# A change to a kernel

A Trainium2 kernel in Tile. Each change is traced through the code before it is run; then its result is given, and at the end why.

## The inputs

From the reference program:

~~~python
D_MODEL = 1024
BATCH = 1
SEQ = 1024
DEPTH = 1
GRID_W = 64
N_HEADS_A = 8
HEAD_DIM = 64
W_ATTN = N_HEADS_A * HEAD_DIM
WIN_H = 8
WIN_W = 16
N_BLOCKS_B = 8
BLOCK_W = 64
W_LRU = N_BLOCKS_B * BLOCK_W
CONV_W = 4
C_LRU = 8.0
SPLITS = (W_ATTN, W_ATTN, W_ATTN, W_ATTN, W_LRU, W_LRU, D_MODEL, D_MODEL)
D_IN = sum(SPLITS)
ALPHA = (2 * DEPTH) ** 0.25
BETA = (8 * DEPTH) ** -0.25
LN_EPS = 1e-5
kernel_name = "hybrid_natten_rglru_deepnorm_encoder"
_drawn_inputs = setup_inputs
def setup_inputs(seed: int = 0) -> dict:
    key = jax.random.key(seed)
    ks = jax.random.split(key, 16)
    f32 = jnp.float32
    D = D_MODEL
    x = jax.random.normal(ks[0], (BATCH, SEQ, D), f32)
    emb_ln_g = 1.0 + 0.01 * jax.random.normal(ks[1], (D,), f32)
    emb_ln_b = 0.01 * jax.random.normal(ks[2], (D,), f32)
    w_in = jax.random.normal(ks[3], (DEPTH, D, D_IN), f32) * D ** -0.5
    rpb = 0.1 * jax.random.normal(ks[4], (DEPTH, N_HEADS_A, 2 * WIN_H - 1, 2 * WIN_W - 1), f32)
    conv_w = jax.random.normal(ks[5], (DEPTH, CONV_W, W_LRU), f32) * CONV_W ** -0.5
    conv_b = 0.01 * jax.random.normal(ks[6], (DEPTH, W_LRU), f32)
    lru_gate_w = jax.random.normal(ks[7], (DEPTH, 2, 2, N_BLOCKS_B, BLOCK_W, BLOCK_W), f32) * BLOCK_W ** -0.5
    lru_gate_b = 0.01 * jax.random.normal(ks[8], (DEPTH, 2, 2, N_BLOCKS_B, BLOCK_W), f32)
    a_c = jax.random.uniform(ks[9], (DEPTH, 2, W_LRU), f32, 0.9, 0.999)
    a_base = a_c ** (1.0 / C_LRU)
    lru_lambda = jnp.log(a_base) - jnp.log1p(-a_base)
    w_branch_attn = jax.random.normal(ks[10], (DEPTH, W_ATTN, D), f32) * (W_ATTN ** -0.5) * BETA
    w_branch_lru = jax.random.normal(ks[11], (DEPTH, W_LRU, D), f32) * (W_LRU ** -0.5) * BETA
    b_merge = 0.01 * jax.random.normal(ks[12], (DEPTH, 2, D), f32)
    w_out = jax.random.normal(ks[13], (DEPTH, D, D), f32) * (D ** -0.5) * BETA
    ln_g = 1.0 + 0.01 * jax.random.normal(ks[14], (DEPTH, D), f32)
    ln_b = 0.01 * jax.random.normal(ks[15], (DEPTH, D), f32)
    return {"x": x, "emb_ln_g": emb_ln_g, "emb_ln_b": emb_ln_b, "w_in": w_in, "rpb": rpb,
            "conv_w": conv_w, "conv_b": conv_b, "lru_gate_w": lru_gate_w, "lru_gate_b": lru_gate_b,
            "lru_lambda": lru_lambda, "w_branch_attn": w_branch_attn, "w_branch_lru": w_branch_lru,
            "b_merge": b_merge, "w_out": w_out, "ln_g": ln_g, "ln_b": ln_b}
def setup_inputs(seed=0):
    import zlib
    import numpy as np
    out = dict(_drawn_inputs(seed))
    spreads = {}
    factors = {'emb_ln_g': 5.257,
     'emb_ln_b': 4.091,
     'rpb': 8.0,
     'conv_b': 5.943,
     'lru_gate_b': 64.0,
     'w_branch_attn': 3.997,
     'b_merge': 35.963,
     'ln_g': 33.115,
     'ln_b': 32.956}
    for name, (base, spread) in spreads.items():
        noise = np.random.default_rng([zlib.crc32(name.encode()), seed]).standard_normal(out[name].shape)
        drawn = base * np.exp(spread * noise) if base else spread * noise
        out[name] = __import__('jax').numpy.asarray(drawn.astype(out[name].dtype))
    for name, factor in factors.items():
        out[name] = (out[name] * factor).astype(out[name].dtype)
    return out
~~~

## The kernel

This version passes the check below. Parts that the changes do not touch are left out, as marked.

~~~python
import itertools
import math
from contextlib import ExitStack
import concourse.bass as bass
import concourse.tile as tile
from concourse import mybir
from concourse._compat import with_exitstack
from concourse.masks import make_identity
F32 = mybir.dt.float32
F32R = mybir.dt.float32r
AF = mybir.ActivationFunctionType
ALU = mybir.AluOpType
P = 128
S = 1024
D = 1024
NK = D // P
H = 8
DH = 64
GR, GC = 16, 64
NT = S // P
HALF = 512
ALPHA = 2.0 ** 0.25
EPS = 1e-5
TWICE = 4.0
C_LRU = 8.0
N_PAIR = 17
WARM = 18, 4, 6
CONV_AT = (14, 31, 52, 73)
# ... lines 29 to 35 stand in the diff
BLOCKS = (1, 0, 6, 4, 3, 2, 5, 7)
SCORES = (0, 1, 2, 5, 6, 7, 3, 4)
PV_LAG = 3
FILL = (16, 20, 20, 20, 20, 20, 20, 20, 12)
BIAS_W = 7 * P
SM_CW, SM_CB, SM_GB, SM_LAM, SM_BM, SM_LN, SM_N = 0, 16, 20, 36, 44, 60, 76
HALVES = ((slice(0, 64), slice(64, P)), (slice(64, P), slice(0, 64)))
TILES = [(slice(0, GR), slice(8 * i, 8 * i + 8)) for i in range(NT)]
def near(t):
    return range(max(t - 1, 0), min(t + 2, NT))
def tiled(ap, n):
    return ap[:, n * HALF:(n + 1) * HALF].rearrange("p (j r c) -> p j r c", r=GR, c=8)
def gridded(ap, n):
    return ap.rearrange("p (r j c) -> p j r c", r=GR, c=8)[:, 4 * n:4 * n + 4]
@with_exitstack
def encoder_kernel(ctx, tc, x, xt, gb1, gb, w_qk, w_v, w_s, w_ba, w_bb, w_gate, smalls, bias, w_out, out):
    nc = tc.nc
    V, A, G, PE, SP = nc.vector, nc.scalar, nc.gpsimd, nc.tensor, nc.sync
    def pool(name, side="left", **kw):
        return tc.alloc_tile_pool(name=name, bufs=1, side=side, reuse_waits="tile", **kw)
    ps0 = tc.alloc_tile_pool(name="ps0", bufs=4, space=bass.MemoryType.PSUM, reuse_waits="tile")
    psg = tc.alloc_tile_pool(name="psg", bufs=1, space=bass.MemoryType.PSUM, reuse_waits="tile")
    banks = [ps0]
    dram = tc.alloc_tile_pool(name="dram", bufs=1, space=bass.MemoryType.DRAM)
    cst = pool("cst")
    hb = pool("hb")
    wsp = pool("wsp")
    hts = [pool(f"ht{c}") for c in (4, 3, 1, 2)]
    hb12 = pool("hb12", "right")
    turns = []
    places = itertools.chain((0, 1, 2, 3, 0, 1, 3, 0, 3, 2, 1, 3, 2, 0, 1), itertools.cycle((2, 3, 0, 1)))
    def bank(name):
        if turns:
            return banks[0].tile([P, HALF], F32, tag=next(turns[0]), bufs=2, name=name)
        if banks[0] is ps0:
            return ps0.tile([P, HALF], F32, tag=f"b{next(places)}", bufs=1, name=name)
        return banks[0].tile([P, HALF], F32, tag="bank", name=name)
    h_d = dram.tile([NT, P, D], F32, name="h_d")
    v_d = dram.tile([4, P, NT, 4 * DH], F32, name="v_d")
    q_d = dram.tile([H // 2, P, 2, S], F32, name="q_d")
    k_d = dram.tile([H // 2, P, 2, S], F32, name="k_d")
    rs_d = dram.tile([H, NT, P], F32, name="rs_d")
    za_d = dram.tile([4, P, S], F32, name="za_d")
    zb_d = dram.tile([4, P, S], F32, name="zb_d")
# ... lines 80 to 95 stand in the diff
                for c in "hl"]
    B11 = pair(hb, [P, 4, HALF], "b11")
    B21 = pair(hb, [P, 4, HALF], "b21")
    B22 = pair(hb, [P, 4, HALF], "b22")
    B12 = pair(hb12, [P, 4, HALF], "b12")
    blocks = [[B11, B12], [B21, B22]]
    def lo_of(eng, lo, full, hi):
        eng.tensor_tensor(lo, full, hi.bitcast(F32), ALU.subtract)
    def mm3(o, ops, quantum=None, first=True, last=True):
        prods = [p for (lh, ll), (rh, rl) in ops for p in ((lh, rh), (ll, rh), (lh, rl))]
        for i, (a, b) in enumerate(prods):
            PE.matmul(o, a, b, start=first and i == 0, stop=last and i == len(prods) - 1,
                      skip_group_check=not (first and last))
            if quantum and i % quantum == quantum - 1:
                yield
    def run(gen):
        for _ in gen:
            pass
    OPS = ("a11", "a12", "s2", "s1", "s3", "s4", "a22")
    INTO = dict(s2="a11", s3="a11", a22="a11", s4="s1")
    wpl = pool("wpl", "right")
    ln = pool("ln", "right")
    order = tc.manual_schedule(engines={V.engine, A.engine, G.engine, SP.engine})
    order.__enter__()
    v_tags = [f"w{o}{c}" for o in OPS for c in "hl"] + ["a11", "a22"]
    wv = [[wsp.tile([P, HALF], F32R, tag=t, bufs=2 if t == "a22" else 1, name=f"wv{c}{k}")
           for k, t in enumerate(v_tags[8 * c:8 * c + 8])] for c in range(2)]
    gb_t = [[wsp.tile([P, HALF], F32, tag=f"s{2 * z + c + 1}", name=f"gb{z}{c}") for c in range(2)] for z in range(2)]
# ... lines 124 to 133 left out
    def qk_hi(m):
        qk_w[m] = pair(wpl, [P, NK, P], f"wqk{m}", tag="w", bufs=2)
        A.copy(qk_w[m][0][:], qk_s[m][:])
    def qk_lo(m):
        hi, lo = qk_w[m]
        lo_of(G, lo[:], qk_s.pop(m)[:], hi[:])
# ... lines 140 to 150 left out
    def load_wv(c):
        for part in ((0,), (1,)) if c == 0 else ((0, 1),):
            k = 2 * (c % 2) + part[0]
            SP.dma_start(wvs[c // 2][:, k:k + len(part), :], w_v[c][:, part[0]:part[-1] + 1])
    def wv_hi(k):
        A.copy(wv[0][k][:], wvs[k // 4][:, k % 4, :])
    def wv_lo(k):
        lo_of(G, wv[1][k][:], wvs[k // 4][:, k % 4, :], wv[0][k][:])
    def warm_up(n):
        for _ in range(n):
            PE.matmul(clock[:, :P], zero[:], zero[:], start=True, stop=True)
    gps = [[psg.tile([P, HALF], F32, name=f"gps{z}{c}") for c in range(2)] for z in range(2)]
    halves = [slice(c * HALF, (c + 1) * HALF) for c in range(2)]
    def gb_spread(z, c):
        for k in range(4):
            r = 8 * z + 4 * c + k
            PE.transpose(gps[z][c][:, k * P:(k + 1) * P], gb_col[:, r:r + 1].to_broadcast([P, P]), ident[:])
    def gb_copy(z, c):
        A.copy(gb_t[z][c][:], gps[z][c][:])
    def ln_stats(i):
        st, mv, e = (ln.tile([P, n], F32, tag=f"ln{n}{c}", bufs=2, name=f"ln{i}{c}")
                     for n, c in ((12, "t"), (2, "m"), (4, "e")))
        sts[i] = st, mv, e[:, 3:4], e[:, 0:3]
        sd, ve = sts[i][2:]
        for c in range(2):
            V.bn_stats(st[:, 6 * c:6 * c + 6], xs[i][:, halves[c]])
        V.bn_aggr(mv[:], st[:].rearrange("p (c s) -> p c s", c=2))
# ... lines 178 to 184 stand in the diff
    def ln_rstd(i):
        st, mv, sd, ve = sts[i]
        V.reciprocal(sd, sd)
        V.tensor_scalar(ve[:, 1:2], sd, sd, ve[:, 0:1], ALU.mult, ALU.mult)
        V.tensor_scalar(sd, ve[:, 1:2], 1.5, sd, ALU.add, ALU.mult)
    def ln_v(i, c):
        z, (st, mv, sd, ve), sl = xs[i], sts[i], halves[c]
        V.scalar_tensor_tensor(z[:, sl], z[:, sl], mv[:, 0:1], gps[0][c][:], ALU.subtract, ALU.mult)
        if c == 0:
            ln_rstd(i)
        V.scalar_tensor_tensor(z[:, sl], z[:, sl], sd, gps[1][c][:], ALU.mult, ALU.add)
    def ln_scale(i):
        z, (st, mv, sd, ve) = xs[i], sts[i]
        ln_rstd(i)
        V.tensor_scalar(ve[:, 2:3], mv[:, 0:1], -1.0, sd, ALU.mult, ALU.mult)
        A.activation(z[:], z[:], AF.Identity, bias=ve[:, 2:3], scale=sd)
    def ln_g(i):
        z = xs[i]
        for c in range(2):
            for w, op in enumerate((ALU.mult, ALU.add)):
                G.tensor_tensor(z[:, halves[c]], z[:, halves[c]], gb_t[w][c][:], op)
    def keep(i):
        SP.dma_start(h_d[i], xs[i][:])
    xts, bcs, bcp, both_xt = {}, {}, {}, [None]
    def load_xt(i):
        pl, tag = {4: (hts[3], "ht2h"), 5: (hts[0], "ht4h"), 7: (hts[0], "ht4l")}.get(i, (None, None))
        if pl:
# ... lines 212 to 217 left out
    def sts_rest(i):
        ln_rstd(i)
        st, mv, sd, ve = sts[i]
        V.tensor_scalar(kept[:, 2 * i - 8:2 * i - 7], mv[:, 0:1], -1.0, sd, ALU.mult, ALU.mult)
        V.tensor_copy(kept[:, 2 * i - 7:2 * i - 6], sd)
# ... lines 223 to 226 left out
    def spread_copy(i):
        bcs[i] = wsp.tile([P, 1, P], F32, tag=f"s{i - 3}", name=f"bc{i}")
        A.copy(bcs[i][:, 0], bcp[i][:, P:2 * P])
    def centred(i):
        for kk in range(2):
            t = xts[i][:, 4 * kk:4 * kk + 4, :]
            V.tensor_tensor(t, t, bcp[i][:, :P].unsqueeze(1).to_broadcast([P, 4, P]), ALU.subtract)
            G.tensor_tensor(t, t, bcs[i][:].to_broadcast([P, 4, P]), ALU.mult)
    def affine(i, *kks):
        for kk in kks or BOTH:
            tps[i, kk] = pst.tile([P, HALF], F32, tag="bank", name=f"tp{i}_{kk}")
            for k4 in range(4):
                k = 4 * kk + k4
                g, b = (sm[:, SM_LN + 8 * z + k:SM_LN + 8 * z + k + 1] for z in range(2))
                A.activation(tps[i, kk][:, k4 * P:(k4 + 1) * P], xts[i][:, k, :], AF.Identity, bias=b, scale=g)
            turn_hi(i, kk)
            if kk == 0:
                tag = ("a22", "a21", "a12", "a22")[i - 4]
                tt[i, 3] = wsp.tile([P, 4, P], F32, tag=tag, bufs=2 if tag == "a22" else 1, name=f"t3_{i}")[:]
                A.copy(tt[i, 3], tp4(i, 0))
# ... lines 247 to 252 left out
        for k4 in range(4):
            k = 4 * kk + k4
            PE.transpose(tp[:, k4 * P:(k4 + 1) * P], xs[i][:, k * P:(k + 1) * P], ident[:])
    def ti(i):
        return slice((i % 4) * P, (i % 4 + 1) * P)
    def tp4(i, kk):
        return tps[i, kk][:].rearrange("p (k t) -> p k t", k=4)
    def turn_hi(i, kk):
        A.copy(blocks[kk][i // 4][0][:, :, ti(i)], tp4(i, kk))
    def turn_lo(i, kk):
        hi, lo = blocks[kk][i // 4]
        lo_of(V, lo[:, :, ti(i)], tp4(i, kk), hi[:, :, ti(i)])
    Ts = {}
    tt = {}
    def f(t, i):
        return t[:, :, ti(i)].bitcast(F32)
    def t_full(i):
        t12 = ln.tile([P, 2, 4, P], F32, tag="x", bufs=5, name=f"t12_{i}")
        tt[i, 1], tt[i, 2] = t12[:, 0], t12[:, 1]
        t1, t2, t3 = (tt[i, c] for c in (1, 2, 3))
        u0, u1 = tp4(i, 0), tp4(i, 1)
        V.tensor_tensor(t1, u0, f(B11[0], i), ALU.subtract)
        V.tensor_tensor(t1, t1, f(B11[1], i), ALU.subtract)
        V.tensor_tensor(t2, u1, t1, ALU.subtract)
        V.tensor_tensor(t3, u1, t3, ALU.subtract)
    def t_last(i):
        t4 = tt[i, 4] = tt[i, 2]
        V.tensor_tensor(t4, f(B21[0], i), t4, ALU.subtract)
# ... lines 281 to 287 stand in the diff
    vos, vn = {}, {}
    def v_part(i, kind, ks):
        if i not in vos:
            vos[i], vn[i] = bank(f"v{i}"), 0
        for k in ks:
            a = blocks[k // 4][i // 4][kind == "a"][:, k % 4, ti(i)]
            PE.matmul(vos[i][:], a, wv[kind == "w"][k][:], start=vn[i] == 0, stop=vn[i] == 23)
            vn[i] += 1
    outs = {}
    def v_hi(i):
        vs = outs["v", i] = ln.tile([P, H, 2, DH], F32R, tag="vs", bufs=2, name=f"vs{i}")
        A.copy(vs[:, :, 0, :], vos[i][:].rearrange("p (h d) -> p h d", d=DH))
    def v_lo(i):
        vs = outs["v", i]
        lo_of(V, vs[:, :, 1, :], vos.pop(i)[:].rearrange("p (h d) -> p h d", d=DH), vs[:, :, 0, :])
    def v_store(i):
        SP.dma_start(v_d[:, :, i, :].rearrange("h p c -> p h c"),
                     outs.pop(("v", i))[:].rearrange("p (h e) z d -> p h (e z d)", e=2).bitcast(F32))
    qos = {}
    def q_part(m, n, cols=slice(0, HALF)):
        if (m, n) not in qos:
            qos[m, n] = bank(f"q{m}_{n}")
        run(mm3(qos[m, n][:, cols], [([t[:, 4 * kk + k, :] for t in qk_w[m]], [t[:, k, cols] for t in blocks[kk][n]])
                                     for kk in range(2) for k in range(4)]))
    def q_hi(m, n):
        qs = outs["q", m, n] = ln.tile([P, 2, HALF], F32R, tag="vs", bufs=2, name=f"q{m}{n}")
        A.activation(qs[:, 0, :], qos[m, n][:], AF.Copy, scale=0.125)
    def q_lo(m, n):
# ... lines 316 to 339 left out
    def s_hi(p, o):
        if p < N_PAIR:
            s_w[p, o] = pair(wsp, [P, 4, P], f"w{o}_{p}", tag="w" + o)
            (G.tensor_copy if p and o in HI_POOL else A.copy)(s_w[p, o][0][:], s_a[p, o])
    def s_lo(p, o):
        if p < N_PAIR:
            hi, lo = s_w[p, o]
            lo_of(G if p and o in LO_POOL else V, lo[:], s_a[p, o], hi[:])
# ... lines 348 to 363 left out
    A.copy(gb_col[:], clock[:, 256:272])
# ... lines 365 to 373 left out
    for ks in (slice(0, 2), slice(2, 4)):
        A.copy(B11[0][:, ks, ti(0)], tp4(0, 0)[:, ks])
# ... lines 376 to 445 left out
    def t_places(*cs):
        for c in cs:
            Ts[c] = pair(hts[(4, 3, 1, 2).index(c)], [P, 4, HALF], f"ht{c}", tag=f"ht{c}")
# ... lines 449 to 477 left out
    spread_copy(4)
    centred(4)
    qk_prep(1)
    stats_t(5)
    v_part(2, "a", KS)
    v_part(3, "h", KS)
    v_part(3, "w", K0)
    spread(5)
    spread_copy(5)
    stats_t(6)
    centred(5)
    v_hi(2)
    v_part(3, "w", K1)
    v_part(3, "a", K0)
    spread(6)
    spread_copy(6)
    affine(4, 0)
    ln_sums(7)
    centred(6)
    v_lo(2)
    v_store(2)
    affine(4, 1)
    sts_rest(7)
    v_part(3, "a", K1)
    v_hi(3)
    lows_t(4)
    v_lo(3)
# ... lines 505 to 510 stand in the diff
    q_hi(0, 0)
    q_lo(0, 0)
# ... lines 513 to 521 stand in the diff
    t_lo(5, 2, 1, 3)
    affine(6)
    q_hi(1, 0)
    q_lo(1, 0)
    q_store(1, 0)
    affine(7)
    lows_t(6)
    t_full(6)
    s_load(0, "a11", "a12")
    for i in (4, 5):
        for kind in "hwa":
            v_part(i, kind, KS)
    v_hi(4)
    v_hi(5)
    t_hi(6, 2, 1, 3)
    t_lo(6, 2, 1, 3)
    s_load(0, "a21", "a22")
    v_lo(4)
    v_store(4)
    s_load(1, "a21")
    v_lo(5)
    v_store(5)
    lows_t(7)
    t_full(7)
    for kind in "hwa":
        v_part(6, kind, KS)
    v_hi(6)
    v_lo(6)
    v_store(6)
    t_hi(7, 2, 1, 3)
    t_lo(7, 2, 1, 3)
    s_load(1, "a12")
    s_sum(0, "s1", "s2", "s3", "s4")
    for kind in "hwa":
        v_part(7, kind, KS)
    v_hi(7)
    v_lo(7)
    s_load(1, "a11")
    v_store(7)
    for o in OPS[:3]:
        s_hi(0, o)
        s_lo(0, o)
    q_part(0, 1)
    for o in OPS[3:5]:
        s_hi(0, o)
        s_lo(0, o)
    q_hi(0, 1)
    q_lo(0, 1)
    q_store(0, 1)
    s_load(1, "a22")
    q_part(1, 1)
    for o in OPS[5:]:
        s_hi(0, o)
# ... lines 575 to 603 stand in the diff
        V.tensor_scalar(t0[:], lam, -1.0, None, ALU.mult)
        V.tensor_tensor(t0[:], lam, t0[:], ALU.min)
        A.activation(t0[:], t0[:], AF.Exp)
        yield
        V.tensor_scalar(t1[:], t0[:], 2.0, None, ALU.add)
        V.reciprocal(t1[:], t1[:])
        V.tensor_tensor(t0[:], t0[:], t1[:], ALU.mult)
        V.tensor_tensor(t1[:], t0[:], t0[:], ALU.mult)
        V.tensor_scalar(t2[:], t1[:], 1.0 / 21.0, 1.0 / 19.0, ALU.mult, ALU.add)
        yield
        for n in (17, 15, 13, 11, 9, 7, 5, 3, 1):
            V.tensor_tensor(t2[:], t2[:], t1[:], ALU.mult)
            V.tensor_scalar(t2[:], t2[:], 1.0 / n, None, ALU.add)
            if n in (13, 7, 1):
                yield
        V.tensor_tensor(t2[:], t2[:], t0[:], ALU.mult)
        V.tensor_scalar(t0[:], lam, -1.0, 0.0, ALU.mult, ALU.max)
        V.scalar_tensor_tensor(t0[:], t2[:], 2.0, t0[:], ALU.mult, ALU.add)
        V.tensor_scalar(sp[:], t0[:], C_LRU, None, ALU.mult)
        V.tensor_scalar(nsp[:], t0[:], -C_LRU, None, ALU.mult)
        yield
# ... lines 625 to 631 stand in the diff
        def consume(mi, n, add, o):
            dst = gridded(ups[m0 + mi][:, 2:2 + S], n)
            if add is None:
                A.copy(dst, tiled(o[:], 0))
            else:
                V.tensor_tensor(dst, tiled(add[:], 0), tiled(o[:], 0), ALU.add)
            return []
        return consume
    def take_zg(dst, m0, name, col=None):
        def consume(mi, n, add, o, c=None):
            c = o if c is None else c
            if add is not None:
                V.tensor_tensor(c[:], add[:], o[:], ALU.add)
            z = ev.tile([P, HALF], F32, tag="z", bufs=5, name=f"{name}{m0}{mi}{n}")
            def squash():
                bias = {} if col is None else dict(bias=smh[:, col + m0 + mi:col + m0 + mi + 1])
                A.activation(z[:], c[:], AF.Tanh, scale=0.5, **bias)
            def store():
                if col is None:
                    V.scalar_tensor_tensor(z[:], z[:], 1.0, c[:], ALU.add, ALU.mult)
                SP.dma_start(dst[m0 + mi][:, n * HALF:(n + 1) * HALF], z[:])
            return [squash, store]
        return consume
    def take_q():
        def consume(mi, n, add, o, c=None):
            c = o if c is None else c
            if add is not None:
                V.tensor_tensor(c[:], add[:], o[:], ALU.add)
            t = lru.tile([P, 2, HALF], F32R, tag=("us0", "r", "i", "us1")[2 * mi + n], name=f"q2{mi}{n}")
# ... lines 661 to 667 left out
    def take_k(m0):
        def consume(mi, n, add, o, c=None):
# ... lines 670 to 672 left out
            tag, w = ("uc", S) if (mi, n) == (1, 1) else ("up", S + 3)
            t = lru.tile([P, w], F32R, tag=tag, bufs=2, name=f"k{m0}{mi}{n}")
            hi, lo = t[:, :HALF], t[:, HALF:S]
            def high():
                A.copy(hi, c[:])
            def store():
                lo_of(V, lo, c[:], hi)
                SP.dma_start(k_d[m0 + mi][:, :, halves[n]], t[:, :S].rearrange("p (z f) -> p z f", z=2).bitcast(F32))
# ... lines 681 to 685 left out
    def conv_stage(t, slot):
        cw = SM_CW + 4 * t
        def begin():
            uc = lru.tile([P, S], F32, tag="uc", bufs=2, name=f"uc{t}")
# ... lines 690 to 692 left out
            A.activation(uc[:], ups[t][:, 0:S], AF.Identity, bias=sm[:, SM_CB + t:SM_CB + t + 1], scale=sm[:, cw:cw + 1])
        def tap(j):
            uc = ucs[t][0]
            V.scalar_tensor_tensor(uc[:], ups[t][:, j:j + S], sm[:, cw + j:cw + j + 1], uc[:], ALU.mult, ALU.add)
        def split(b):
            uc, us = ucs[t][:2]
            own, other = HALVES[b]
            us[b] = lru.tile([P, S], F32R, tag=f"us{b}", name=f"us{t}_{b}")
            A.copy(us[b][own], uc[own])
# ... lines 702 to 705 left out
        def weights():
            gw = ucs[t][2] = pair(lru, [P, 4, P], f"gw{t}", tag="gw")
            A.copy(gw[0][:], ucs[t][3][:])
        def weights_lo():
            hi, lo = ucs[t][2]
            lo_of(G, lo[:], ucs[t][3][:], hi[:])
# ... lines 712 to 720 left out
    def gate_stage(t, d, slot):
        g = {}
        def gates(b):
            uc, us, gw, _ = ucs[t]
            if b == 0:
                for c in "ria":
                    g[c] = lru.tile([P, S], F32, tag=c, name=f"{c}{t}_{d}")
            o = psd.tile([P, 2, HALF], F32, tag="gates", name=f"g{t}{d}{b}")
            for n in range(2):
                for z, w in enumerate(gw):
                    PE.matmul(o[:, n, :], w[:, 2 * d + b, :], us[b][:, n * HALF:(n + 1) * HALF], start=z == 0, stop=z == 1)
            g["o"] = o[:].rearrange("p n f -> p (n f)")
        def sigmoid(b, c):
            own, other = HALVES[b]
            src = own if c == "r" else other
            col = SM_GB + (d * 2 + b) * 4 + t
            A.activation(g[c][own], g["o"][src], AF.Sigmoid, bias=sm[src, col:col + 1])
        def gated_input():
            G.tensor_tensor(g["i"][:], g["i"][:], ucs[t][0][:], ALU.mult)
        def decay():
            A.activation(g["a"][:], g["r"][:], AF.Exp, scale=nsp[:, d * 4 + t:d * 4 + t + 1])
        def growth():
            w = g["w"] = lru.tile([P, S], F32, tag="wh", bufs=2, name=f"w{t}_{d}")
            A.activation(w[:], g["r"][:], AF.Tanh, scale=sp[:, d * 4 + t:d * 4 + t + 1])
        def square():
            A.activation(g["r"][:], g["a"][:], AF.Square)
        def left():
            V.scalar_tensor_tensor(g["w"][:], g["r"][:], 1.0, g["w"][:], ALU.add, ALU.mult)
# ... lines 749 to 755 stand in the diff
            G.tensor_tensor(g["w"][:], g["i"][:], g["w"][:], ALU.mult)
        def scan():
            st = -1 if d else 1
            w = g["w"]
            V.tensor_tensor_scan(w[:, ::st], g["a"][:, ::st], w[:, ::st], 0.0, ALU.mult, ALU.add)
            if d == 0:
                hsum[t] = w
        def fetch():
            for n in range(2):
                zs = g["out", n] = ev.tile([P, HALF], F32, tag="z", bufs=5, name=f"zs{t}_{n}")
                SP.dma_start(zs[:], zb_d[t][:, n * HALF:(n + 1) * HALF])
        def total():
            V.tensor_tensor(hsum[t][:], g["w"][:], hsum[t][:], ALU.add)
        def gated(n):
            zs = g["out", n]
            V.tensor_tensor(tiled(zs[:], 0), gridded(hsum[t][:], n), tiled(zs[:], 0), ALU.mult)
            SP.dma_start(yb_d[t][:, n * HALF:(n + 1) * HALF], zs[:])
        for b in range(2):
            at(slot + 2 * b, 1, lambda b=b: gates(b))
            for c in "ri":
                at(slot + 2 * b + 1, 1, lambda b=b, c=c: sigmoid(b, c))
        at(slot + 4, 0, gated_input)
        at(slot + 4, 1, decay)
        at(slot + 5, 1, growth)
        at(slot + 6, 1, square)
        at(slot + 7, 1, left)
        at(slot + 8, 1, root)
# ... lines 783 to 791 left out
    def late_pools():
        lru.release()
        late["wb"] = pool("wb", "right")
        late["ybp"] = pool("ybp", "right")
        late["yb"] = pair(late["ybp"], [P, 4, S], "yb")
# ... lines 797 to 799 left out
    def yb_hi(t):
        hi, lo = late["yb"]
        A.copy(hi[:, t, :], lo[:, t, :].bitcast(F32))
# ... lines 803 to 809 left out
    def b_split(which, j, eng=None):
        if j < NK:
            st = b_w[which, j]
            hi, lo = b_w[which, j] = pair(late["wb"], [P, 4, P], f"wb{which}{j}", tag="wb", bufs=2)
            if eng is A:
                A.copy(hi[:], st[:])
            else:
                G.tensor_copy(hi[:], st[:])
            lo_of(G, lo[:], st[:], hi[:])
# ... lines 819 to 825 left out
    def load_q(h):
        hd = late["hd" if h % 2 else "hd0"]
        q = hd.tile([P, S], F32R, tag="qs", name=f"qs{h}")
        bt = hd.tile([P, BIAS_W], F32, tag="bias", name=f"bias{h}")
        SP.dma_start(q[:].bitcast(F32), q_d[h // 2][HALVES[h % 2][0]].rearrange("p z s -> (p z) s"))
        SP.dma_start(bt[:], bias[h])
        heads[h] = q, bt
    def load_k(h):
        k = late["hd"].tile([P, 2, S], F32R, tag="ks", bufs=2, name=f"ks{h}")
        SP.dma_start(k[:].rearrange("p z s -> p (z s)").bitcast(F32),
                     k_d[h // 2][HALVES[h % 2][0]].rearrange("p z s -> p (z s)").unsqueeze(1).to_broadcast([DH, 2, 2 * S]))
# ... lines 837 to 842 left out
        return lambda: take_zg(ga_d, 2 * j, "ga", 0)
    def gates_b(j):
        return lambda: take_zg(gb_d, 2 * j, "gb", 8)
    takes = [take_q, lambda: take_u(0), lambda: take_zg(zb_d, 0, "zb"), lambda: take_zg(za_d, 0, "za"), gates_a(0), gates_a(1),
             lambda: take_u(2), gates_b(0), lambda: take_zg(zb_d, 2, "zb"), gates_a(2), gates_b(1),
             lambda: take_k(0), gates_a(3), lambda: take_k(2), lambda: take_zg(za_d, 2, "za"), gates_b(2), gates_b(3)]
    ln_row, hw = [], {}
    def gains_in():
        for z in range(2):
            t = lru.tile([P, D], F32, tag="wh", bufs=2, name=f"ln_row{z}")
            SP.dma_start(t[:], gb1[:, z].broadcast_to([P, D]))
            ln_row.append(t)
    def tokens_in(i, tag):
        hw[i] = lru.tile([P, D], F32, tag=tag, bufs=2 if tag == "uc" else 1, name=f"hw{i}")
        SP.dma_start(hw[i][:], x[i])
    def tokens_scaled(i):
        n = 2 * i - 8
        A.activation(hw[i][:], hw[i][:], AF.Identity, bias=kept[:, n:n + 1], scale=kept[:, n + 1:n + 2])
    def tokens_gained(i, z, c):
        t = hw[i][:, halves[c]]
        G.tensor_tensor(t, t, ln_row[z][:, halves[c]], (ALU.mult, ALU.add)[z])
    def tokens_out(i):
        SP.dma_start(h_d[i], hw[i][:])
    for i, tag, (s0, s1, later) in zip(range(4, NT), ("a", "uc", "r", "a"), TOKENS_AT):
        at(s0, 1, lambda i=i, tag=tag: tokens_in(i, tag))
        at(s1, 1, lambda i=i: tokens_scaled(i))
        for slot, (c, z) in zip(later, itertools.product(BOTH, BOTH)):
            at(slot, 1, lambda i=i, z=z, c=c: tokens_gained(i, z, c))
# ... lines 871 to 877 stand in the diff
    for n, slot in enumerate(GATE_AT):
        gate_stage(n // 2, n % 2, slot)
    at(LATE_AT[0], 1, late_pools)
    at(LATE_AT[0] + 1, 1, lambda: b_load(1, 1))
    at(LATE_AT[0] + 2, 1, lambda: b_split(1, 0))
    at(LATE_AT[0] + 7, 1, lambda: b_split(1, 1))
    for t, slot in enumerate(LATE_AT[1:]):
        at(slot, 1, lambda t=t: yb_load(t))
        at(slot + 2, 1, lambda t=t: yb_hi(t))
        at(slot + 3, 0, lambda t=t: yb_lo(t))
    at(HEAD_AT, 1, head_pool)
    at(HEAD_AT, 1, lambda: load_k(0))
    at(HEAD_AT, 1, lambda: load_head(1))
    at(HEAD_AT - 3, 1, head_start)
    RHS = dict(a11=B11, s2=T2, s3=T3, s1=T1, a12=B21, a22=T4, s4=B22)
    ue, ub, takers = {}, {}, {}
    def evacuate(p, k):
        if p < 0:
            return []
        bk, take = ub[p], takers[p]
        def u(c):
            ue[c] = ev.tile([P, HALF], F32, tag=f"u{c}", name=f"u{c}_{p}")
            return ue[c][:]
        x = bk["a11"]
        if k == 0:
            A.copy(u(1), x[:])
        elif k == 1:
            return take(0, 0, ue[1], bk["a12"])
        elif k == 2:
            A.copy(u(2), x[:])
        elif k == 3:
            A.copy(u(3), bk["s1"][:])
# ... lines 910 to 956 left out
    for slot in range(7 * N_PAIR + 4):
# ... lines 958 to 981 left out
        for f in todo.pop((slot, 1), ()):
            f()
        if p == N_PAIR:
            ending(k)
    assert not todo
    banks[0].release()
    psd.release()
    pst = tc.alloc_tile_pool(name="pst", bufs=1, space=bass.MemoryType.PSUM, reuse_waits="tile")
    yb = late["yb"]
    yap = pool("yap")
    ya = [{(k, n): yap.tile([P, HALF], F32R, tag=f"y{z}{k}{n}", name=f"ya{z}{k}{n}") for k in range(4) for n in BOTH}
          for z in BOTH]
    at0 = pool("at0")
    acc = [pst.tile([P, HALF], F32, tag=f"acc{g}", name=f"acc{g}") for g in range(2)]
    probs = [[at0.tile([P, P * len(near(t))], F32, name=f"p{z}_{t}") for t in range(NT)] for z in range(2)]
    vvs, sums, scs, tps, pts, attns, rsb, gates = {}, {}, {}, {}, {}, {}, {}, {}
    def load_v(hp):
        if hp < 4:
            vvs[hp] = at0.tile([P, NT, 2, 2 * DH], F32R, tag="vv", bufs=2, name=f"vv{hp}")
            SP.dma_start(vvs[hp][:].rearrange("p b e c -> p b (e c)").bitcast(F32), v_d[hp])
    def score(h, t):
        q, k, _ = heads[h]
        keys = slice(near(t).start * P, near(t).stop * P)
        o = scs[h, t] = pst.tile([P, HALF], F32, tag="s", bufs=2, name=f"s{h}_{t}")
        for z in range(2):
            PE.matmul(o[:, :P * len(near(t))], q[:, t * P:(t + 1) * P], k[:, z, keys], start=z == 0, stop=z == 1)
    def biased(h, t):
# ... lines 1009 to 1015 stand in the diff
                               accum_out=sums[h][0][:, t:t + 1])
    def exped(h, t):
        w = P * len(near(t))
        A.activation(probs[h % 2][t][:], scs.pop((h, t))[:, :w], AF.Exp, bias=sums[h][0][:, t:t + 1], scale=-1.0,
                     accum_out=sums[h][1][:, t:t + 1])
    def turned(h, b):
        tp = tps[h, b] = pst.tile([P, HALF], F32, tag="tp", bufs=2, name=f"pt{h}_{b}")
        for n, t in enumerate(near(b)):
            z = near(t).index(b)
            PE.transpose(tp[:, n * P:(n + 1) * P], probs[h % 2][t][:, z * P:(z + 1) * P], ident[:])
    def span(b):
        return slice(0, P * len(near(b)))
    def turned_hi(h, b):
        pt = pts[h, b] = pair(at0, [P, 3 * P], f"pt{h}_{b}", tag="pt", bufs=5)
        A.copy(pt[0][:, span(b)], tps[h, b][:, :P * len(near(b))])
    def turned_lo(h, b):
        pt = pts[h, b]
        lo_of(V, pt[1][:, span(b)], tps.pop((h, b))[:, :P * len(near(b))], pt[0][:, span(b)])
    def values(h, b):
        lo, hi = P * near(b).start, P * near(b).stop
        for z, pt in enumerate(pts[h, b]):
            for n in ((1,) if b > 4 else (0,) if b < 3 or b == 4 else BOTH):
                cut(h, b, n, z, pt, max(lo, n * HALF), min(hi, (n + 1) * HALF))
            if b == 3:
                cut(h, 4, 1, z, pts[h, 4][z], HALF, HALF + 256)
        for c in (() if b == 4 else (3, 4) if b == 3 else (b,)):
            del pts[h, c]
# ... lines 1043 to 1046 left out
    def finish_a(h, g):
        rsb["t", g] = ev.tile([P, HALF], F32, tag=f"u{1 + g}", name=f"pvt{h}_{g}")
        A.copy(rsb["t", g][0:64], acc[g][64:128, :])
    def finish_v(h, g):
        hp, e = divmod(h, 2)
        if hp not in attns:
            attns[hp] = at0.tile([P, S], F32, tag="attn", name=f"attn{hp}")
        V.tensor_tensor(attns[hp][64 * e:64 * e + 64, g * HALF:(g + 1) * HALF], acc[g][0:64, :], rsb["t", g][0:64], ALU.add)
    def sums_inverted(h):
        V.reciprocal(sums[h][1][:], sums[h][1][:])
    def sums_turned(h, tp):
        sums[h].append(tp)
        PE.transpose(tp[0:NT, 3 * P:], sums[h][1][:], ident[:])
    def sums_out(h):
        r = at0.tile([NT, P], F32, tag="rs", bufs=2, name=f"rs{h}")
        A.copy(r[:], sums[h][2][0:NT, 3 * P:])
        SP.dma_start(rs_d[h], r[:])
    def sums_in(h):
        hp, e = divmod(h, 2)
        if e == 0:
            rsb[hp] = at0.tile([P, S], F32, tag="rsb", name=f"rsb{hp}")
        row = rs_d[h].rearrange("t q -> (t q)").rearrange("(o f) -> o f", o=1)
        SP.dma_start(rsb[hp][64 * e:64 * e + 64, :], row.broadcast_to([64, S]))
    def load_za(hp):
        gates[hp] = at0.tile([P, S], F32, tag="za", name=f"za{hp}")
        SP.dma_start(gates[hp][:], za_d[hp])
    def gate(hp, n):
        G.tensor_tensor(gates[hp][:, halves[n]], gates[hp][:, halves[n]], rsb[hp][:, halves[n]], ALU.mult)
    def gated(h, n):
        hp = h // 2
        at_, (hi, lo) = attns[hp][:, halves[n]], [t[hp, n][:] for t in ya]
        G.tensor_tensor(at_, at_, gates[hp][:, halves[n]], ALU.mult)
        G.tensor_copy(hi, at_)
        lo_of(G, lo, at_, hi)
    def last_half(g):
        h, hp = H - 1, H // 2 - 1
        def product(n):
            at_ = attns[hp][:, halves[n]]
            V.tensor_tensor(at_, at_, gates[hp][:, halves[n]], ALU.mult)
            A.copy(ya[0][hp, n][:], at_)
# ... lines 1087 to 1107 left out
    for unit in range(-NT, H * NT + PV_LAG):
        h, c = divmod(unit, NT)
        before, b = divmod(unit - 1, NT)
        pv, pb = divmod(unit - PV_LAG, NT)
# ... lines 1112 to 1154 left out
        want = sum(FILL[:h + 1]) + FILL[min(h + 1, H)] * (c + 1) // NT
        while filled < want and next(fill, True) is None:
            filled += 1
        if unit == H * NT:
# ... lines 1159 to 1172 left out
    assert filled == sum(FILL)
# ... lines 1174 to 1183 left out
    def high(o, c, src, pl, tag, **kw):
        t = hi[o, c] = place((o, "h", c), pl, tag, **kw)
        A.copy(t[:], src)
# ... lines 1187 to 1197 left out
    def split(slot):
        j, n = divmod(slot, 2)
        c, o, m = j % 4, got[slot], late["m", j, n]
        if n == 0:
            name = ("a11", "a12")[j // 4]
            high(name, c, o[:], ap, f"{name}h{c}")
            A.copy(m[:], o[:])
        elif j >= 4:
            high("a22", c, o[:], late["mp"], f"m{j}1")
    def split_lo(slot):
        j, n = divmod(slot, 2)
        c = j % 4
        if j < 4 and n:
            t = raw["s3", c] = place(("s3", c), ap, f"s3l{c}", F32)
            minus(t[:], late["m", c, 0][:], late["m", c, 1][:], G)
            return
        name = (("a11",), ("a12", "a22"))[j // 4][n]
        if name == "a12":
            low(name, c, late["m", j, 0][:], ap, f"{name}l{c}", G)
# ... lines 1217 to 1229 left out
    for unit in range(H * NT + PV_LAG, H * NT + PV_LAG + 3):
# ... lines 1231 to 1233 left out
    for slot in range(16):
# ... lines 1235 to 1242 left out
    def t1(c):
        t = raw["t1", c] = place(("t1", c), wop, f"t1{c}", F32)
        minus(t[:], raw["b12", c][:], raw["b11", c][:], G)
    def t2(c):
        t = raw["t2", c] = place(("t2", c), yap, f"y0{c}1", F32)
        minus(t[:], raw["b22", c][:], raw["t1", c][:], G)
    def t3(c):
        t = raw["t3", c] = raw["b12", c]
        minus(t[:], raw["b22", c][:], t[:], G)
    def t4(c):
        t = raw["t4", c] = raw["b21", c]
        minus(t[:], t[:], raw["t2", c][:])
# ... lines 1255 to 1257 left out
    def w_low(o, c, full, *home):
        homes[o, c] = spare.pop()
        spare.append(home)
        low(o, c, full[:], *homes[o, c], G)
# ... lines 1262 to 1268 left out
    for c in range(4):
# ... lines 1270 to 1274 left out
        job(2 * c + 3, t1, c)
# ... lines 1276 to 1278 left out
        jobs[16].insert(c, lambda c=c: low("b21", c, raw["b21", c][:], yap, f"y1{c}1", G))
        job(16 + c, lambda c: z_load(c, 0, 0, ev, "z", bufs=5), c)
        job(17, gb_load, c // 2, c % 2)
        job(17, t2, c)
        job(18 + c, t4, c)
        job(17 + c, lambda c: w_high("t2", c, yap, f"y1{c}0"), c)
        job(18 + c, lambda c: w_low("t2", c, raw["t2", c], yap, f"y0{c}1"), c)
        job(18 + c, lambda c: high("s1", c, late["m", c, 1][:], yap, f"y0{c}0"), c)
        job(19 + c, lambda c: w_high("t1", c, ev, *((f"u{c + 1}",) if c < 3 else ("z",)), **({} if c < 3 else dict(bufs=5))), c)
        job(20 + c, lambda c: w_low("s1", c, late["m", c, 1], late["mp"], f"m{c}1"), c)
        job(10 + c, t3, c)
        job(21 + c, lambda c: z_load(c, 0, 1, ap, f"a11l{c}"), c)
        job(22 + c, lambda c: w_high("b22", c, wop, f"b11h{c}"), c)
        job(22 + c, lambda c: w_low("t1", c, raw["t1", c], wop, f"t1{c}"), c)
        job(26 + c, lambda c: w_low("b22", c, raw["b22", c], wop, f"b22{c}"), c)
        job(25 + c, lambda c: w_high("t3", c, ap, f"a11h{c}"), c)
        job(25 + c, lambda c: z_load(c, 1, 1, ap, f"a12h{c}"), c)
        job(25 + c, lambda c: high("s3", c, raw["s3", c][:], ap, f"s3h{c}"), c)
        job(27 + c, lambda c: low("s3", c, raw["s3", c][:], *((ap, f"s3l{c - 1}") if c else (wop, "spare3"))), c)
        job(26 + c, lambda c: w_high("t4", c, *homes["b11", c]), c)
        job(25 + c, lambda c: z_load(c, 1, 0, ap, f"a12l{c}"), c)
    for o, home in (("t3", "b12"), ("t4", "b21")):
        for c in range(4):
            job(30, lambda o, home, c: w_low(o, c, raw[o, c], wop, f"{home}{c}"), o, home, c)
    zp, banksX, banksW, stats = None, {}, {}, {}
    def small(name, n, tag, bufs):
        return zp.tile([P, n], F32, tag=tag, bufs=bufs, name=name)
    def seen(p, r, n, src):
        pieces = [slice(0, 256), slice(256, HALF)] if (p, r) == (3, 1) else [slice(0, HALF)]
        if (p, r) not in stats:
            stats[p, r] = small(f"st{p}{r}", 12 * len(pieces), f"st{len(pieces)}", 7)
        st = stats[p, r]
        for c, part in enumerate(pieces):
            c += n * len(pieces)
# ... lines 1313 to 1319 stand in the diff
        else:
            V.tensor_scalar(ve[:, 0:1], mv[:, 1:2], EPS * TWICE * TWICE, -0.5, ALU.add, ALU.mult)
        next(other, None)
        V.reciprocal(sd[:], sd[:])
        next(other, None)
        V.tensor_scalar(ve[:, 1:2], sd[:], sd[:], ve[:, 0:1], ALU.mult, ALU.mult)
        next(other, None)
        V.tensor_scalar(sd[:], ve[:, 1:2], 1.5, sd[:], ALU.add, ALU.mult)
        for _ in other:
            pass
        return sd, ve
    def mean_var(p, r):
        mv = small(f"mv{p}{r}", 2, "mv", 2)
        V.bn_aggr(mv[:], stats[p, r][:].rearrange("p (c s) -> p c s", s=6))
        return mv
    late_pieces = slice(0, 256), slice(256, HALF)
    def last_piece(c):
        part, o = late_pieces[c], late["y", c]
        V.tensor_tensor(banksW[3][:, part], zs[3, 1, 0][:, part], o[:, :256], ALU.add)
        for _ in range(3):
            yield
        V.bn_stats(stats[3, 1][:, 6 * c:6 * c + 6], banksW[3][:, part])
    def finished(p, r):
        mv = mean_var(p, r)
        sd, ve = newton(mv, f"{p}{r}", last_piece(0) if (p, r) == (2, 1) else iter(()), A)
        A.activation(ve[:, 1:2], ve[:, 2:3], AF.Copy, scale=sd[:])
        def normal(dst, n, part=slice(0, HALF)):
            A.activation(dst[:, part], zs[p, r, n][:, part], AF.Identity, bias=ve[:, 1:2], scale=sd[:])
        def scaled_on(n, *ops, part=slice(0, HALF)):
            z = zs[p, r, n][:, part]
            for c in ops:
                G.tensor_tensor(z, z, gbs[c, n][:, part], (ALU.mult, ALU.add)[c])
# ... lines 1352 to 1384 left out
    for (p, r), slot in IN_BANK.items():
        job(slot, finished_in_bank, p, r)
    def begun(z, o):
        V.scalar_tensor_tensor(z[:], z[:], ALPHA * TWICE, o[:], ALU.mult, ALU.add)
# ... lines 1389 to 1412 left out
    FIRST = [("a11", "b11"), ("a12", "b21"), ("s2", "t2")]
    REST = [("s1", 0), ("s1", 1), ("s4", 0), ("s4", 1), ("s1", 2), ("s3", 0), ("s4", 2), ("a22", 0), ("s1", 3), ("s3", 1),
            ("s4", 3), ("a22", 1), ("s3", 2), ("s3", 3), ("a22", 2), ("a22", 3)]
    OTHER = dict(s1="t1", s4="b22", s3="t3", a22="t4")
# ... lines 1417 to 1428 left out
    for slot in range(16 + len(plan)):
        j, n = divmod(slot, 2)
        if slot == 2:
            at0.release()
# ... lines 1433 to 1436 left out
        if slot == 16:
            zp = pool("zp")
            eps_h = zp.tile([P, 1], F32, name="eps_h")
            G.memset(eps_h[:], -0.5 * EPS * TWICE * TWICE)
# ... lines 1441 to 1470 left out
    mv = mean_var(p, 1)
    def scaled():
        late["right"][0]()
        for n, part in pieces:
            o = (w, x)[n][:, part]
            V.scalar_tensor_tensor(o, o, mv[:, 0:1], gbs[0, n][:, part], ALU.subtract, ALU.mult)
            yield
    sd, ve = newton(mv, "last", scaled())
    for n, part in pieces[2:] + pieces[:2]:
        z = zs[p, 1, n]
        V.scalar_tensor_tensor(z[:, part], (w, x)[n][:, part], sd[:], gbs[1, n][:, part], ALU.mult, ALU.add)
# ... lines 1482 to 1484 left out
    for pl in (zp, ap, yap, late["mp"], cst, wop, late["wb"], ev, dram, pst):
# ... lines 1486 to 1501 left out
def kernel(**inputs):
# ... lines 1503 to 1525 left out
    bias = np.full((H, P, BIAS_W), -1e30, f)
    bias[:, ok] = g["rpb"][0][:, dr[ok], dc[ok]]
# ... lines 1528 to 1530 left out
    args = {
# ... lines 1532 to 1542 left out
        "bias": bias,
# ... lines 1544 to 1551 left out
    o = nc.dram_tensor("out_0_dram", (NT, P, D), F32, kind="ExternalOutput").ap()
# ... lines 1553 to 1560 left out
    return res.reshape(1, S, D)
~~~

## The check

Each version is built for the chip and then run in the instruction-level simulator with its race detector on. The run must end, and the outputs must be finite and agree with the reference within bounds. A version can fail by a data race, a semaphore race, a deadlock, NaN or inf, wrong values, a read of memory that it has not written, or a refusal by the build. The simulator fills memory that was never written with NaN and refuses most reads of bytes that still belong to an earlier tile. Tile gives a tile its slot at its first write; tiles of one tag take their slots in the order in which the code first writes them, while other ready work may be reordered; a deadlock over slots is found when the kernel is built. The race detector takes semaphore waits and drains, with what follows from them, as order. Queue order serves between TensorE's matmuls and transposes, except in the row-tile case below; on another engine it does not order a compute instruction's write after an earlier compute instruction's read, whatever the distance. It also counts as data races, when nothing orders them, two engines on one PSUM bank and 32-partition quadrant, reads included; two matmuls from different row tiles of one tiling mode into one bank and quadrant; and two Pool instructions in which different Q7 cores both read or both write the same 16 partitions, the cores being counted from each operand's start partition. A wait on an engine's compute instruction covers its earlier compute instructions. Most reads of SBUF or PSUM bytes last written under another tensor's name are refused, padding included.

## Change 1, to the kernel above

~~~diff
--- before.py
+++ after.py
@@ -29,7 +29,8 @@
 GATE_AT = (21, 31, 42, 52, 63, 73, 84, 94)
 LATE_AT = (109, 109, 110, 111, 112)
 HEAD_AT = 116
-TOKENS_AT = ((1, 3, (4, 5, 6, 7)), (2, 5, (7, 8, 10, 11)), (10, 12, (12, 13, 14, 15)), (9, 14, (18, 19, 20, 22)))
+TOKENS_AT = ((1, 3, (4, 5, 6, 7)), (2, 5, (8, 9, 10, 11)), (3, 8, (12, 13, 14, 15)), (10, 13, (16, 17, 18, 19)))
+RATES_AT = (1, 2, 3, 4, 6, 7)
 LO_POOL = ("a11", "a22")
 HI_POOL = ("a12", "s2", "s1", "s3", "s4")
 U_PAIRS = (1, 6)
@@ -80,16 +81,16 @@
     yb_d = dram.tile([4, P, S], F32, name="yb_d")
     ga_d = dram.tile([NK, P, S], F32, name="ga_d")
     gb_d = dram.tile([NK, P, S], F32, name="gb_d")
+    few = cst.tile([P, 8], F32, name="few")
+    eps_t, eps_z, warm = (few[:, c:c + 1] for c in range(3))
+    smh = cst.tile([P, 16], F32, name="smh")
     ident = cst.tile([P, P], F32, name="ident")
     make_identity(nc, ident[:])
-    eps_t = cst.tile([P, 1], F32, name="eps_t")
-    V.memset(eps_t[:], EPS)
-    eps_z = cst.tile([P, 1], F32, name="eps_z")
-    V.memset(eps_z[:], EPS * TWICE * TWICE)
-    smh = cst.tile([P, 16], F32, name="smh")
+    V.memset(eps_t, EPS)
+    V.memset(eps_z, EPS * TWICE * TWICE)
+    A.activation(warm, eps_t, AF.Sqrt)
     kept = cst.tile([P, 8], F32, name="kept")
-    warm = cst.tile([P, 1], F32, name="warm")
-    A.activation(warm[:], eps_t[:], AF.Sqrt)
+    sp, nsp, t0, t1, t2 = (cst.tile([P, 8], F32, name=f"sp{c}") for c in range(5))
     sm = cst.tile([P, SM_N], F32, name="sm")
     def pair(pl, shape, name, **kw):
         return [pl.tile(shape, F32R, name=f"{name}_{c}", **({**kw, "tag": kw["tag"] + c} if "tag" in kw else kw))
@@ -178,7 +179,7 @@
         V.tensor_scalar(ve[:, 0:1], mv[:, 1:2], EPS, -0.5, ALU.add, ALU.mult)
     def ln_root(i):
         st, mv, sd, ve = sts[i]
-        A.activation(sd, mv[:, 1:2], AF.Sqrt, bias=eps_t[:])
+        A.activation(sd, mv[:, 1:2], AF.Sqrt, bias=eps_t)
     def ln_sums(i):
         ln_stats(i)
         ln_root(i)
@@ -281,7 +282,7 @@
         V.tensor_tensor(t4, t4, f(B21[1], i), ALU.add)
     def t_hi(i, *cs):
         for c in cs:
-            (G.tensor_copy if i == 5 and c < 4 or (i, c) == (7, 4) else A.copy)(Ts[c][0][:, :, ti(i)], tt[i, c])
+            (G.tensor_copy if i < 6 and c < 4 else A.copy)(Ts[c][0][:, :, ti(i)], tt[i, c])
     def t_lo(i, *cs):
         for c in cs:
             lo_of(G, Ts[c][1][:, :, ti(i)], tt[i, c], Ts[c][0][:, :, ti(i)])
@@ -505,6 +506,9 @@
     v_store(3)
     q_part(0, 0, slice(256, HALF))
     t_full(4)
+    t_places(1, 2, 3)
+    t_hi(4, 2, 1, 3)
+    t_lo(4, 2, 1, 3)
     affine(5)
     q_part(1, 0)
     spread(7)
@@ -513,9 +517,6 @@
     q_store(0, 0)
     spread_copy(7)
     centred(7)
-    t_places(1, 2, 3)
-    t_hi(4, 2, 1, 3)
-    t_lo(4, 2, 1, 3)
     lows_t(5)
     t_full(5)
     t_hi(5, 2, 1, 3)
@@ -575,29 +576,23 @@
         s_lo(0, o)
     t_places(4)
     T1, T2, T3, T4 = (Ts[c] for c in (1, 2, 3, 4))
-    t_last(4)
-    t_hi(4, 4)
-    t_last(5)
-    t_hi(5, 4)
-    t_last(6)
-    t_last(7)
-    t_hi(6, 4)
+    for i in (4, 5):
+        t_last(i)
+        t_hi(i, 4)
     q_hi(1, 1)
     q_lo(1, 1)
     q_store(1, 1)
-    for i in (4, 5, 6):
+    for i in (6, 7):
+        t_last(i)
+        t_hi(i, 4)
+    for i in range(4, 8):
         t_lo(i, 4)
-    t_hi(7, 4)
-    t_lo(7, 4)
     for pl in (ln, wpl, hb12, pst, ps0):
         pl.release()
     psd = tc.alloc_tile_pool(name="psd", bufs=1, space=bass.MemoryType.PSUM, reuse_waits="tile")
     banks[0] = tc.alloc_tile_pool(name="ps6", bufs=6, space=bass.MemoryType.PSUM, reuse_waits="tile")
     ev = pool("ev", "right")
     lru = pool("lru", "right")
-    sp = lru.tile([P, 8], F32, name="sp")
-    nsp = lru.tile([P, 8], F32, name="nsp")
-    t0, t1, t2 = (lru.tile([P, 8], F32, name=f"sp{c}") for c in range(3))
     lam = sm[:, SM_LAM:SM_LAM + 8]
     def decay_rates():
         V.tensor_scalar(smh[:], sm[:, SM_BM:SM_BM + 16], 0.5, None, ALU.mult)
@@ -625,7 +620,7 @@
     ups, ucs, hsum = {}, {}, {}
     def take_u(m0):
         for m in (m0, m0 + 1):
-            up = lru.tile([P, S + 3], F32, tag="up", bufs=2, name=f"up{m}")
+            up = lru.tile([P, S + 32], F32, tag="up", bufs=2, name=f"up{m}")
             V.memset(up[:, 0:2], 0.0)
             V.memset(up[:, S + 2:S + 3], 0.0)
             ups[m] = up
@@ -749,7 +744,7 @@
         def root():
             A.activation(g["w"][:], g["w"][:], AF.Sqrt)
         def tables():
-            A.activation(warm[:], eps_t[:], AF.Sigmoid)
+            A.activation(warm, eps_t, AF.Sigmoid)
         def inputs():
             first = S - 1 if d else 0
             V.memset(g["w"][:, first:first + 1], 1.0)
@@ -871,7 +866,7 @@
         at(later[-1] + 1, 1, lambda i=i: tokens_out(i))
     at(TOKENS_AT[0][0], 1, gains_in)
     rates = decay_rates()
-    for slot in range(8, 14):
+    for slot in RATES_AT:
         at(slot, 1, lambda: next(rates))
     for t, slot in enumerate(CONV_AT):
         conv_stage(t, slot)
@@ -1009,7 +1004,7 @@
         w = P * len(near(t))
         b0 = 0 if t == 0 else 5 * P if t == NT - 1 else 2 * P
         if h not in sums:
-            sums[h] = [at0.tile([P, NT], F32, tag=f"sum{c}", bufs=2, name=f"sum{c}{h}") for c in "ms"]
+            sums[h] = [at0.tile([P, 2 * NT], F32, tag=f"sum{c}", bufs=2, name=f"sum{c}{h}")[:, :NT] for c in "ms"]
         o = scs.pop((h, t))
         s = scs[h, t] = at0.tile([P, 3 * P], F32, tag="sc", bufs=2, name=f"sc{h}_{t}")
         V.tensor_tensor_reduce(s[:, :w], o[:, :w], heads[h][2][:, b0:b0 + w], -1.0, 3.0e38, ALU.add, ALU.min,
@@ -1313,7 +1308,7 @@
             V.bn_stats(st[:, 6 * c:6 * c + 6], src[:, part])
     def newton(mv, name, other, eng=V):
         sd, ve = small(f"sd{name}", 1, "sd", 2), small(f"ve{name}", 3, "ve", 2)
-        A.activation(sd[:], mv[:, 1:2], AF.Sqrt, bias=eps_z[:])
+        A.activation(sd[:], mv[:, 1:2], AF.Sqrt, bias=eps_z)
         if eng is A:
             A.activation(ve[:, 0:1], mv[:, 1:2], AF.Identity, bias=eps_h[:], scale=-0.5)
             A.activation(ve[:, 2:3], mv[:, 0:1], AF.Copy, scale=-1.0)
~~~

### Trace

1. Hunks, in order.
 - Constants: `TOKENS_AT` moves; new `RATES_AT` of six slots.
 - `few` [P,8] replaces three [P,1] tiles (`eps_t`, `eps_z`, `warm` become columns); `smh` moves; `sp, nsp, t0..t2` go from `lru` to `cst`.
 - `ln_root`, `newton`, `tables`: operand spelling only.
 - `t_hi`: engine choice, so i=4, c<4 goes to Pool and (7,4) goes to ScalarE.
 - `t_places(1,2,3)`, `t_hi(4..)`, `t_lo(4..)` move up before `affine(5)`.
 - T4 block: `t_last`/`t_hi`/`t_lo` are reordered around `q_hi(1,1)`.
 - `up` is widened to S+32 (tag "up").
 - `decay_rates` slots; `sums` becomes a [P,2*NT] tile cut to NT.

2. `few`. `V.memset(eps_t, EPS)` and `V.memset(eps_z, ...)` write columns 0 and 1; `A.activation(warm, eps_t, AF.Sqrt)` writes column 2. The readers `ln_root` and `newton` come later and read columns 0 and 1, written under the name `few`. `tables` rewrites column 2 only. Each column is a [P,1] SBUF operand, legal as an ACTIVATE bias pointer. Closed.

3. Space. `cst`: three 32-byte tiles become one, and five 32-byte tiles come in: +96 bytes. `lru`: -160, and "up" goes from 4108 bytes (padded 4128) to 4224, twice: +192, net +32. `at0`: two tags × two buffers × 32 = +128. The peaks grow by at most about 224 bytes. No total can be formed from the printed lines, so only a small risk is left.

4. `up` contents. Writers: columns 0:2, S+2:S+3, and 2:2+S by `gridded`. Reader: `ups[t][:, j:j+S]` with j at most 3, ending at column 1026. Columns 1027..1055 are never read. Closed.

5. `sums`. `[:, :NT]` gives a view; `sums[h][0][:, t:t+1]` and `sums[h][1][:]` index inside it. The transpose of `sums[h][1][:]` still sees 8 columns and writes `tp[0:NT, 3 * P:]`. Closed.

6. Earlier `t_hi(4, 2, 1, 3)`. `Ts[2][0]` has tag "ht2h" in `hts[3]`, which `load_xt(4)` also uses for `xts[4]`. Is `xts[4]` still to be read? Its readers `centred(4)`, `affine(4, 0)` and `affine(4, 1)` all stand before `t_full(4)`. The lines now crossed are `affine(5)` (`xts[5]`, "ht4h"), `q_part(1, 0)`, `spread(7)`, q stores, `spread_copy(7)`, and `centred(7)` ("ht4l"). None of these touches ht1, ht2 or ht3. `xts[6]` is read by `affine(6)`, after the block in both versions. The sources are `tt[4,1]`, `tt[4,2]` in `ln` and `tt[4,3]` in `wsp`, all SBUF, so Pool may read them (the Trainium skill, PSUM page, bars Pool from PSUM only). Tile supplies the V-to-Pool wait on `t_full(4)`. Closed.

7. T4 block. `t_last(i)` overwrites `tt[i, 2]`, whose last reader is `t_lo(i, 2, ...)`, earlier in the code for every i. `t_hi(i, 4)` has c=4, so it runs on ScalarE, and each follows its own `t_last`. The `t_lo(i, 4)` calls all follow before `ln` is released. Closed.

8. `decay_rates` has yields after Exp, after `t2`, at n = 13, 7, 1, and at the end: six. `RATES_AT` has six entries. `smh` is written at slot 1, before the gate takers that read it (takes index 4 at the earliest). `sp` and `nsp` are complete at slot 7; `decay` first runs at GATE_AT 21+4. Closed.

9. `TOKENS_AT` by hand, with tags "a", "uc", "r", "a":
 - hw[4] "a": in 1, scaled 3, gained 4-7, out 8.
 - hw[5] "uc": in 2, scaled 5, gained 8-11, out 12.
 - hw[6] "r": in 3, scaled 8, gained 12-15, out 16. Before, in 10 and out 16.
 - hw[7] "a": in 10, scaled 13, gained 16-19, out 20.
 Tag "a" with one buffer: hw[4] is out at slot 8, hw[7] in at 10. Fine. The next user of "a" is `gate_stage` from slot 21, after 20. Fine. "uc" has two buffers and `conv_stage(0)` begins from about 14, after 12. Fine.

10. Tag "r", one buffer. Who else uses it? `gate_stage` from 21, and `take_q`: `tag=("us0", "r", "i", "us1")[2 * mi + n]`, so the tile `q201` at (mi, n) = (0, 1). When is that first written? `takes[0]` is `take_q`; `U_PAIRS = (1, 6)` agrees with `take_u` standing at indices 1 and 6, so `take_q` belongs to pair 0, whose products run in slots 0 to 6. `evacuate` gives (0,0) at k=1 and bank copies at k = 2 and 3, so (0,1) comes at k of 4 or more: slot 4 or later. The loop has only 4 slots past the 7 × 17 products, so the lag is short; even an evacuation one whole pair late gives slot 13 at most. The exact slot is in lines left out, but the window 4 to 13 lies wholly after slot 3, and the returned functions that write the tile follow closely.

11. Did the former version agree with this? There hw[6] came in at slot 10 and out at 16. `q201` held "r" first, was stored, and only then did hw[6] take the slot. That is a forward order and needs no cycle. The new hw[6] takes "r" at slot 3, before `q201`.

12. Can `q201` then wait for hw[6] safely? hw[6] is released only after `SP.dma_start(h_d[i], hw[i][:])` at slot 16, which needs `tokens_gained(6, ...)` on Pool at slots 12-15. SP, V, A and G are held in code order by `tc.manual_schedule(engines={V.engine, A.engine, G.engine, SP.engine})`. The first write of `q201` waits for that SP DMA. The DMA that stores `q201` to `q_d` stands on SP before slot 16's `tokens_out(6)`, so SP must issue the q store first. The q store waits for `q201` to be written, the write waits for the "r" slot, and the slot waits for `tokens_out(6)`, later on SP. This is a cycle. The same holds through the writing engine if its blocked instruction precedes `tokens_scaled(6)` at slot 8 on ScalarE.

13. Is there an escape? One would be `q201` first written before slot 3, ruled out by k at least 4. Another would be first written after slot 16, which would hold pair 0's results for six or more slots beyond its evacuation. The bodies in lines 661 to 667 and the slot loop are left out, so this is not shown with complete certainty. A second buffer would help, but the `lru.tile` call for `q201` is printed up to its tag and `name` with no `bufs`, hw gives `bufs=1` for "r", and the pool has `bufs=1`.

14. Weighing. The moved T work, the column views and the padding close. The small growth in space is a minor risk. The slot cycle over tag "r" between hw[6] and the q tile of pair 0 is independent of timing, and a deadlock over slots is found at the build, before any run. The forecast is a deadlock.

Verdict before the run: it deadlocks (chance of passing: 10 in 100).

### Result

The version deadlocked.

~~~text
DeadlockException: Deadlock detected!
Tile q201_1220 (needed by I-1255, InstActivation from kernel.py::657) is waiting for a slot of tag 'r' of pool 'lru' (bufs=1); all of that tag's slots are held by hw6_1155.
If the tiles on a line above must be live at the same time, raise bufs= for their tag or give some of them another tag.
  line 1548, in kernel: with tile.TileContext(nc, schedule_with_timeline_sim=True) as tc:
~~~

## Trying a fix

Steps 10 to 12 found this. `q201_1220`, needed by activation I-1255, waits for the one "r" slot that `hw6_1155` holds, since the third `TOKENS_AT` entry now loads at slot 3. A repair must load `hw6` after `q201`; slot 10 did so, without another buffer.

~~~diff
--- before.py
+++ after.py
@@ -30,5 +30,5 @@
 LATE_AT = (109, 109, 110, 111, 112)
 HEAD_AT = 116
-TOKENS_AT = ((1, 3, (4, 5, 6, 7)), (2, 5, (8, 9, 10, 11)), (3, 8, (12, 13, 14, 15)), (10, 13, (16, 17, 18, 19)))
+TOKENS_AT = ((1, 3, (4, 5, 6, 7)), (2, 5, (8, 9, 10, 11)), (10, 12, (12, 13, 14, 15)), (10, 13, (16, 17, 18, 19)))
 RATES_AT = (1, 2, 3, 4, 6, 7)
 LO_POOL = ("a11", "a22")
~~~

Loading `hw6` at slot 10 restores the order of the passing version: `q201` takes "r", is stored, then gives the slot up. Scaling at 12 is queued before the first gain at 12, and the output at 16 precedes the gates from slot 21. No space is added. The "a" and "uc" lifetimes stay disjoint. A fault that the build had not yet reached, in the space total or a later pool, remains possible. Chance of passing: 87 in 100.

The patched version passed the check.

The run confirms that loading `hw6` at slot 10 breaks the cycle; no hunk was tested alone, and the patched version was not run on a chip. The patch cures the fault and gives up the earlier load and scaling of `hw6`. "A repair must load `hw6` after `q201`" is too narrow: the message also offers a second buffer for "r", which would need the space, or another tag, perhaps "uc", of whose two buffers the printed lines use only one, for `hw5`, until slot 12.

## Why change 1 failed

The rule, from the code and the message: a tag with one slot must be given back before its next first write, by work that the engines held in code order by `manual_schedule` can still reach. Before the change, the third `TOKENS_AT` entry, with its load at slot 10, protected the tag: `q201` had been written and stored by then. The `t_hi` hunk has no part in it.

On a chip. The build stops while the instructions are being ordered, so no program exists and nothing reaches a chip.

The trace in hindsight. Steps 10 to 12 decided it. Step 3's sum for `cst`, -64 + 160 = +96 bytes, holds.

Step 10's "slot 4 or later" rested on the omitted slot loop and `take_q` body; the message settles that `q201` came after `hw6`, and the patched version that a load at slot 10 is late enough. Step 12 offered two closing edges, the q store on SP and ScalarE; the message names an activation but not which edge closes the cycle. Step 13's doubt about a write after slot 16 is settled by the deadlock.

To carry over. When a tile's load is moved earlier in a hand-ordered schedule, list the other users of its tag and check that the tile holding the slot can reach its last use without anything that waits behind the next user's blocked first write.
